# A change to a kernel

A Trainium2 kernel in raw Bass for eight cores. Each change is traced through the code before it is run; then its result is given, and at the end why.

## The inputs

From the reference program:

~~~python
D_MODEL = 1024
BATCH = 1
SEQ = 512
DEPTH = 1
FOX_HEADS = 16
FOX_HEAD_DIM = 64
FOX_WIDTH = FOX_HEADS * FOX_HEAD_DIM
Q_BLOCK = 128
FORGET_BIAS_CENTER = 3.0
GLA_HEADS = 4
GLA_KEY_DIM = D_MODEL // 2
GLA_VAL_DIM = D_MODEL
GLA_HK = GLA_KEY_DIM // GLA_HEADS
GLA_HV = GLA_VAL_DIM // GLA_HEADS
GLA_GATE_RANK = 16
GLA_GATE_NORMALIZER = 16.0
GLA_CHUNK = 64
SPLIT_SIZES = (FOX_WIDTH, FOX_WIDTH, FOX_WIDTH, FOX_HEADS,
               GLA_KEY_DIM, GLA_KEY_DIM, GLA_VAL_DIM, GLA_GATE_RANK, GLA_VAL_DIM,
               D_MODEL, D_MODEL)
IN_COLS = int(sum(SPLIT_SIZES))
SPLIT_POINTS = tuple(int(p) for p in np.cumsum(SPLIT_SIZES)[:-1])
PEER_HEADS = 8
PEER_NKEYS = 128
PEER_N_EXPERTS = PEER_NKEYS * PEER_NKEYS
PEER_QDIM = 256
PEER_HALF = PEER_QDIM // 2
PEER_TOPK = 16
PEER_TOKEN_CHUNK = 128
ALPHA = (2.0 * DEPTH) ** 0.25
BETA = (8.0 * DEPTH) ** -0.25
LN_EPS = 1e-5
RMS_EPS = 1e-6
kernel_name = 'fox_gla_peer_deepnorm_hybrid'
def setup_inputs(seed: int = 0) -> dict:
    key = jax.random.key(seed)
    ks = jax.random.split(key, 20)
    D = D_MODEL
    def nrm(k, shape, scale):
        return jax.random.normal(k, shape, jnp.float32) * scale
    x = nrm(ks[0], (BATCH, SEQ, D), 1.0)
    col_scale = (1.0, 1.0, BETA, 1.0, 1.0, 1.0, BETA, 1.0, 1.0, 1.0, 1.0)
    col_vec = jnp.concatenate([jnp.full((n,), s, jnp.float32) for n, s in zip(SPLIT_SIZES, col_scale)])
    w_in = nrm(ks[1], (DEPTH, D, IN_COLS), D ** -0.5) * col_vec
    b_fgate = FORGET_BIAS_CENTER + nrm(ks[2], (DEPTH, FOX_HEADS), 0.5)
    w_gla_g2 = nrm(ks[3], (DEPTH, GLA_GATE_RANK, GLA_KEY_DIM), GLA_GATE_RANK ** -0.5)
    b_gla_g2 = nrm(ks[4], (DEPTH, GLA_KEY_DIM), 0.1)
    gla_norm_g = 1.0 + nrm(ks[5], (DEPTH, GLA_HV), 0.05)
    w_br_fox = nrm(ks[6], (DEPTH, FOX_WIDTH, D), FOX_WIDTH ** -0.5 * BETA)
    w_br_gla = nrm(ks[7], (DEPTH, GLA_VAL_DIM, D), GLA_VAL_DIM ** -0.5 * BETA)
    w_o = nrm(ks[8], (DEPTH, D, D), D ** -0.5 * BETA)
    ln1_g = 1.0 + nrm(ks[9], (DEPTH, D), 0.05)
    ln1_b = nrm(ks[10], (DEPTH, D), 0.02)
    peer_wq = nrm(ks[11], (DEPTH, D, PEER_HEADS * PEER_QDIM), D ** -0.5)
    peer_subkeys = nrm(ks[12], (DEPTH, PEER_HEADS, 2, PEER_NKEYS, PEER_HALF), PEER_HALF ** -0.5)
    peer_u = nrm(ks[13], (DEPTH, PEER_N_EXPERTS, D), D ** -0.5)
    peer_v = nrm(ks[14], (DEPTH, PEER_N_EXPERTS, D), BETA)
    ln2_g = 1.0 + nrm(ks[15], (DEPTH, D), 0.05)
    ln2_b = nrm(ks[16], (DEPTH, D), 0.02)
    return {'x': x, 'w_in': w_in, 'b_fgate': b_fgate, 'w_gla_g2': w_gla_g2, 'b_gla_g2': b_gla_g2,
            'gla_norm_g': gla_norm_g, 'w_br_fox': w_br_fox, 'w_br_gla': w_br_gla, 'w_o': w_o,
            'ln1_g': ln1_g, 'ln1_b': ln1_b, 'peer_wq': peer_wq, 'peer_subkeys': peer_subkeys,
            'peer_u': peer_u, 'peer_v': peer_v, 'ln2_g': ln2_g, 'ln2_b': ln2_b}
def setup_inputs(seed=0):
    import zlib
    import numpy as np
    out = dict(_drawn_inputs(seed))
    spreads = {}
    factors = {'b_gla_g2': 3.095, 'gla_norm_g': 2.897, 'ln2_b': 2.86}
    for name, (base, spread) in spreads.items():
        noise = np.random.default_rng([zlib.crc32(name.encode()), seed]).standard_normal(out[name].shape)
        drawn = base * np.exp(spread * noise) if base else spread * noise
        out[name] = __import__('jax').numpy.asarray(drawn.astype(out[name].dtype))
    for name, factor in factors.items():
        out[name] = (out[name] * factor).astype(out[name].dtype)
    return out
~~~

## The kernel

This version passes the check below. Parts that the changes do not touch are left out, as marked.

~~~python
from contextlib import ExitStack
import concourse.bass as bass
from concourse import mybir
F32 = mybir.dt.float32
F32R = mybir.dt.float32r
BF16 = mybir.dt.bfloat16
U32 = mybir.dt.uint32
ALU = mybir.AluOpType
ACT = mybir.ActivationFunctionType
AX_X = mybir.AxisListType.X
CORES = 8
P = 128
D = 1024
T = 512
OWN = T // CORES
PAST = T - OWN
TB = T // P
KD = D // P
HALF = 512
COLS = 256
PIECE = KD // 2 * COLS
FOX_HEADS, FOX_DIM = 16, 64
PAIRS = FOX_HEADS // 2
GLA_HEADS, GLA_DK, GLA_DV = 4, 128, 256
SUB = 32
SUBS = OWN // SUB
GATE_NORM = 16.0
RANK = 16
PEER_HEADS, NKEYS, TOPK = 8, 128, 16
HEAD_GROUPS = PEER_HEADS // 2
PICKS = HEAD_GROUPS * TOPK
ALPHA = 2.0 ** 0.25
LN_EPS = 1e-5
RMS_EPS = 1e-6
MASKED = -1e30
LARGEST = 3.0e38
DECAY_CAP = 1e17
KB = 1024
ORDER = [(chunk[:-1], int(chunk[-1])) for chunk in """
    gk0 gq1 fq1 gq0 gk1 fq0 fq2 fk0 fq3 fv0 gog0 gog1 gog2 fk1 gog3 gv0 gv1 fv1 gv2 zg0 gv3 zg1 fk2 zg2 zg3 fk3 bg3
    fv2 bg2 zf0 zf1 bg0 fv3 bg1 zf3 zf2 bf0 bf1 bf2 bf3 wo0 wo1 wo2 wo3 wq0 wq1 wq2 wq3 wq4 wq5 wq6 wq7""".split()]
BY_KEY, BY_ROW, WHOLE = ("gk", "fk"), ("fv",), "wq"
AT = {chunk: n for n, chunk in enumerate(ORDER)}
BY_HALVES = ("bf", "wo")
def pieces():
    order = []
    for name, i in ORDER:
        if name not in BY_HALVES:
            order += [(name, i, 0), (name, i, 1)]
        elif i == 0:
            order += [(name, chunk, half) for half in range(2) for chunk in range(D // COLS)]
    return order
PIECE_ORDER = pieces()
PIECES = len(PIECE_ORDER)
SPLIT_PIECES = 2 * AT[WHOLE, 0]
BEHIND = {
# ... lines 57 to 65 left out
GLA_TURN_BEFORE = 6
EXTRAS = [[(step[:-1], int(step[-1])) for step in BEHIND.get(name + str(i), "").split()] for name, i in ORDER]
def unit_of(name, i, blk=0):
    return (name, 2 * i + blk) if name in BY_KEY + BY_ROW else (name, i if name in ("wo", "wq") else i // 2)
def units():
    begun, first, last = {}, {}, {}
    for n, (name, i, half) in enumerate(PIECE_ORDER):
        for blk in range(2):
            unit = unit_of(name, i, blk)
            begun.setdefault(unit, len(begun))
            first.setdefault(unit, n)
            last[unit] = n
    return begun, first, last
UNIT, FIRST_PIECE, LAST_PIECE = units()
DONE_ORDER = sorted(UNIT, key=lambda unit: (LAST_PIECE[unit], unit[1]))
FOLD_KINDS = ("gog", "zf", "zg", "gv")
GATE_KINDS = ("bf", "bg")
ENDING = [[unit for unit in DONE_ORDER if LAST_PIECE[unit] // 2 == n] for n in range(len(ORDER))]
RING = 4
RAW, MORE_RAW = 6, 4
SPLIT, MORE_SPLIT = 4, 2
RAWS, SPLITS = RAW + MORE_RAW, SPLIT + MORE_SPLIT
GV_END = 2 * AT["gv", 3] + 2
def behind_step(step):
    return 2 * next(n for n, steps in enumerate(EXTRAS) if (step, 0) in steps) + 2
def places(last, count, more):
    held = {s: None for s in range(count)}
    place, before = [], []
    for n in range(last):
        held.update({count + s: GV_END - 1 for s, since in enumerate(more) if since == n})
        s = min(held, key=lambda s: (-1 if held[s] is None else held[s], s))
        place.append(s)
        before.append(held[s])
        held[s] = n
    return place, before
PLACE, BEFORE = places(SPLIT_PIECES + RAWS, RAW,
                       [behind_step("gla_norm") + SPLITS] * 2 + [behind_step("gla_turn") + SPLITS] * 2)
PLACE += range(RAWS, RAWS + PIECES - len(PLACE))
BEFORE += [SPLIT_PIECES - 1] * (PIECES - len(BEFORE))
RAW_KB = [128 + 4 * s for s in range(RAW)] + [192, 104, 84, 88] + [152 + 4 * s for s in range(2 * SPLIT)]
PART, PART_BEFORE = places(SPLIT_PIECES, SPLIT, [GV_END + SPLIT - 1] * MORE_SPLIT)
LEAD = {
    "gq0": 5, "gk1": 0, "fq2": 3, "fk0": 5, "gog0": 5, "gog1": 0, "gog2": 2, "gog3": 6, "gv1": 1, "gv2": 6, "zg0": 5,
    "zg1": 1, "fk2": 5, "zg2": 5, "zg3": 5, "fk3": 6, "bg3": 1, "fv2": 1, "bg2": 6, "zf0": 5, "zf1": 0, "bg0": 6,
    "fv3": 6, "zf3": 6, "zf2": 6, "bf0": 2, "bf2": 3, "bf3": 2, "wo0": 0, "wo1": 2, "wo2": 2, "wo3": 2,
}
SPLIT_AT, done = [], 0
for n, (name, i) in enumerate(ORDER):
    upto = max(done, min(2 * n + 2 + LEAD.get(name + str(i), SPLIT), SPLIT_PIECES))
    SPLIT_AT.append(range(done, upto))
    done = upto
GATHERS = [(group, k) for group in range(HEAD_GROUPS) for k in range(TOPK)]
TILES, TILES_KB, TILE_KB = 14, 64, 8
BATCHES = [(group, first, first + 4) for group in range(HEAD_GROUPS) for first in range(0, TOPK, 4)]
BATCHES[-1:] = [(HEAD_GROUPS - 1, TOPK - 4, TOPK - 2), (HEAD_GROUPS - 1, TOPK - 2, TOPK - 1), (HEAD_GROUPS - 1, TOPK - 1, TOPK)]
MOST = 4
ROUTED_FIRST = 2
ROUTE_BEFORE = {1: 2, 3: 3}
START_WARMING, WARMING = 4, 3
X1_BANK = (7, 5)
WO_BANK = (6, 7, 4, 5)
class Steps:
    def __init__(self, eng, sem):
        self.eng, self.sem, self.total = eng, sem, 0
    def did(self, instruction):
        instruction.then_inc(self.sem, 1)
        self.total += 1
        return self.total
    def then(self, instruction):
        self.did(instruction)
        self.eng.wait_ge(self.sem, self.total)
def decoder_layer(nc, xT, x_rows, x_own, key_bias, w_pieces, w_small, b_fgate, w_g2, b_g2, gla_g, ln1_cols, subkeys,
                  uv_tab, ln2_g, ln2_b, out):
    c8 = nc.dram_tensor("c8_scratch", (FOX_HEADS, T), F32).ap()
    with ExitStack() as ctx:
        ctx.enter_context(nc.allow_non_contiguous_dma(reason="small parameter loads"))
        def sem(name):
            return ctx.enter_context(nc.semaphore(name))
        origin = (nc.sbuf_base + 31) // 32 * 32
        def at(name, shape, dt, kb):
            size = 2 if dt == BF16 else 4
            for n in shape[1:]:
                size *= n
            start = origin + int(kb * KB)
            assert start + size <= 229344, (name, start + size)
            return nc.alloc_sbuf_tensor_at(name, shape, dt, offset=start)
        XRAW = at("xT_raw", [P, KD, T], F32, 0)
        FK = at("fox_kT", [P, PAIRS, T], F32, 0)
        RRAW = at("x_rows_raw", [P, TB, D], F32, 16)
        FV = at("fox_v", [P, TB, D], F32, 16)
        XH = at("xT_hi", [P, KD, T], F32R, 32)
        XL = at("xT_lo", [P, KD, T], F32R, 48)
        RH = at("x_rows_hi", [P, TB, D], F32R, 64)
        RL = at("x_rows_lo", [P, TB, D], F32R, 80)
        pr = [at(f"probs{b}", [P, T], F32, 64 + 2 * b) for b in range(2)]
        PT = [at(f"probsT{b}", [P, TB, P], F32, 68 + 2 * b) for b in range(2)]
        FS = at("foxT_parts", [P, PAIRS, P], F32R, 72)
        ZF = at("fox_gate", [P, D], F32, 76)
        ZG = at("gla_gate", [P, D], F32, 80)
        OG = at("out_gate", [OWN, D], F32, 84)
        GO = at("gla_rows", [OWN, D], F32, 88)
        BR = at("fox_rows_gated", [P, D], F32, 92)
        GK = at("gla_kT", [P, GLA_HEADS, T], F32, 96)
        BS = at("decay_sum", [P, GLA_HEADS, T], F32, 104)
        MG = at("gla_rows_gated", [P, D], F32, 96)
        WR = at("w_o_rows", [P, D], F32, 100)
        gn_row = at("gla_norm_rows", [OWN, GLA_DV], F32, 92)
        squares = at("gla_squares", [OWN, D], F32, 104)
        GS = at("glaT_parts", [P, KD, P], F32R, 108)
# ... lines 175 to 177 left out
        AXS = at("gla_tokens_parts", [P, GLA_HEADS, KD, P], F32R, 112)
        raw = [at(f"piece_raw{s}", [P, PIECE], F32, RAW_KB[s]) for s in range(RAWS)]
        hi = [at(f"piece_hi{s}", [P, PIECE], F32R, 152 + 4 * s if s < SPLIT else 112 + 4 * (s - SPLIT))
              for s in range(SPLITS)]
        lo = [at(f"piece_lo{s}", [P, PIECE], F32R, 168 + 4 * s if s < SPLIT else 120 + 4 * (s - SPLIT))
              for s in range(SPLITS)]
        XS = at("x_own_parts", [P, KD, P], F32R, 184)
        BQ = at("fox_q_blocks", [P, PAIRS, P], F32, 188)
        QR = at("q_rows", [P, D], F32, 192)
        GQR = at("gla_q_rows", [P, HALF], F32, 192)
# ... lines 188 to 197 left out
        ATH = at("gla_scores_hi", [P, TB, COLS], F32R, 96)
        ATL = at("gla_scores_lo", [P, TB, COLS], F32R, 100)
        cb = [at(f"c_rows{b}", [P, T], F32, 196 + 2 * b) for b in range(2)]
        ones = at("ones", [P, T], F32, 196)
        QT = at("q_tilde", [P, GLA_HEADS, OWN], F32, 200)
        QI = at("q_inter", [P, GLA_HEADS, OWN], F32, 201)
        KO = at("k_own", [P, SUBS, GLA_HEADS, OWN], F32, 202)
        fold_tmp = [at(f"fold_lo{b}", [OWN, HALF], F32, 200 + 2 * b) for b in range(2)]
        ident = at("ident", [P, P], F32, 204)
        FF = at("fold", [P, P], F32, 204.5)
        fold_bf = at("fold_bf", [OWN, P], BF16, 205)
        mask_bf = at("mask_bf", [OWN, OWN], BF16, 205.25)
        maskT = at("maskT", [P, OWN], F32, 205.375)
        iota = at("iota", [P, TOPK], F32, 205.625)
        bf_col = at("b_fgate_col", [FOX_HEADS, 1], F32, 205.6875)
        bg_col = at("b_g2_col", [P, GLA_HEADS], F32, 205.71875)
# ... lines 214 to 224 left out
        MS = at("mergedT_parts", [P, KD, P], F32R, 32)
        XN = at("x_own_rows", [P, D], F32, 36)
# ... lines 227 to 232 left out
        XA = at("x1_scaled", [P, HALF], F32, 36)
        Y = at("y", [P, HALF], F32, 38)
        stats2 = at("ln2_stats", [P, 2, 6], F32, 56)
        sk = at("subkeysT", [P, 2 * PEER_HEADS, NKEYS], F32, 0)
        PQ = [at(f"peer_q_rows{b}", [P, HALF], F32, 8 + 2 * b) for b in range(2)]
        qT = [at(f"peer_qT{b}", [P, 2, 2, OWN], F32, 12 + b) for b in range(2)]
        left = at("scores_left", [P, 2, NKEYS], F32, 14)
        cand = at("candidates", [P, TOPK, TOPK], F32, 15)
        cand8 = at("candidates_of_8", [P, 8, 8], F32, 22)
        cleft = at("candidates_left", [P, TOPK * TOPK], F32, 16)
        pick = [at(f"pick{p}", [P, TOPK, TOPK], F32, 17 + p) for p in range(2)]
        top_v = at("top_values", [P, 2, TOPK], F32, 19)
        top_i = at("top_places", [P, 2, TOPK], U32, 19.125)
        top_f = at("top_places_f", [P, 2, TOPK], F32, 19.25)
        best = at("best_values", [P, HEAD_GROUPS, TOPK], F32, 19.375)
        pos = at("best_places", [P, TOPK], U32, 19.625)
        pos_ab = at("best_ab", [P, 2, TOPK], U32, 19.6875)
        pos_f = at("best_ab_f", [P, 2, TOPK], F32, 19.8125)
        exp_ij = at("expert_ij", [P, 2, TOPK], F32, 19.9375)
        expert = at("expert", [P, PICKS], U32, 20.125)
        gate = at("gate", [P, HEAD_GROUPS, TOPK], F32, 20.375)
        gsum = at("gate_sum", [P, HEAD_GROUPS], F32, 20.625)
        dots = at("u_dots", [P, HEAD_GROUPS, TOPK], F32, 20.75)
        coef = at("coefficients", [P, HEAD_GROUPS, TOPK], F32, 21)
        sel = [at(f"select{b}", [P, MOST, OWN], F32, 24 + b) for b in range(2)]
        u_junk = [at(f"u_products{b}", [P, D], F32, (60, 32)[b]) for b in range(2)]
        tiles = [at(f"gathered{s}", [P, 2 * D], F32, TILES_KB + TILE_KB * s) for s in range(TILES)]
        PS = [ctx.enter_context(nc.psum_tensor(f"bank{b}", [P, HALF], F32)) for b in range(8)]
        names = """
            consts_made params_loaded kbias_loaded rows_loaded xh_made xl_made rh_made rl_made xs_made act_step
            dve_step misc_hi misc_lo misc_full misc_copied misc_folded pre_full gg_made ff_ln_made ff_min_made c8_made
            c8_stored g_abs_made g_ln_made g_min_made decay_made hi_made lo_dve lo_pool piece_used past_decay own_diff
            own_exp copied past_keys own_ready gq_full gq_read at_full at0_made ath_made atl_made ax_full axh_made
            axl_made fq_full bq_made s_full sneg_made exp_done p_normed t_full pt_made pv_full foxh_made foxl_made
            fv_made fold_lo fold_done sq_made ssq_var ssq_std gla_normed gates_ready gla_gated gt_full gsh_made
            gsl_made m_made mt_full msh_made msl_made wo_full h1_made z_made late_loaded x1r_full var_made std_made
            x1_made x1t_full sk_loaded qt_full qt_made sc_full sc_read best_made gate_exp idx_made gate_made gelu_made
            sel_made u_used v_used half_stats stats_shared xa_made gn_loaded ln2_loaded ln2_full ln2_made var2_made
            std2_made y_made y_stored x1t_act x1t_dve""".split()
        S = {name: sem(name) for name in names}
        x_loaded = [sem(f"x_loaded{part}") for part in range(4)]
        raw_loaded = [sem(f"raw_loaded{s}") for s in range(max(PLACE) + 1)]
        cb_loaded = [sem(f"cb_loaded{b}") for b in range(2)]
        tile_loaded = [sem(f"tile_loaded{s}") for s in range(TILES)]
        FOLD = {unit: n for n, unit in enumerate(u for u in DONE_ORDER if u[0] in FOLD_KINDS)}
        COPIED = {unit: n for n, unit in enumerate(u for u in DONE_ORDER if u[0] not in FOLD_KINDS + GATE_KINDS + BY_ROW)}
        GATED = {unit: n for n, unit in enumerate(u for u in DONE_ORDER if u[0] in GATE_KINDS)}
        piece_places = raw + wq_more
        def loaded(eng, n):
            earlier = [m for m in range(n) if PLACE[m] == PLACE[n]]
            eng.wait_ge(raw_loaded[PLACE[n]], 16 * (len(earlier) + 1))
        def gathered(eng, n):
            eng.wait_ge(tile_loaded[n % TILES], 16 * (n // TILES + 1))
        def wait_unit(eng, unit):
            eng.wait_ge(S["piece_used"], LAST_PIECE[unit] + 1)
            return PS[UNIT[unit] % RING]
        def wait_read(eng, unit):
            name, i = unit
            if name in FOLD_KINDS:
                eng.wait_ge(S["fold_done"], FOLD[unit] + 1)
            elif name in GATE_KINDS:
                eng.wait_ge(S["m_made"], GATED[unit] + 1)
            elif name in BY_ROW:
                eng.wait_ge(S["fv_made"], i + 1)
            else:
                eng.wait_ge(S["copied"], COPIED[unit] + 1)
        block = ctx.enter_context(nc.Block())
        @block.sync
        def _(sp):
            def after(n):
                if n == 2 * AT["gk", 1] + 1:
                    sp.dma_start(RRAW[:, :, :], x_rows.rearrange("(b p) d -> p b d", p=P)).then_inc(S["rows_loaded"], 16)
                if n == 2 * AT["bf", 3] + 1:
                    sp.wait_ge(S["piece_used"], 2 * AT["fv", 3] + 2)
                    for dst, src in ((XN[0:OWN, :], x_own), (XN[OWN:P, :], x_own), (ln_cols[:, :, :], ln1_cols)):
                        sp.dma_start(dst, src).then_inc(S["late_loaded"], 16)
                    for j, src in enumerate((ln2_g, ln2_b)):
                        sp.dma_start(ln2_rows[:, j, :], src).then_inc(S["ln2_loaded"], 16)
                if n == 2 * AT["wq", 1] + 1:
                    sp.wait_ge(S["s_full"], PAIRS)
                    sp.dma_start(sk[:, :, :], subkeys).then_inc(S["sk_loaded"], 16)
            def load_x(part):
                k = slice(2 * part, 2 * part + 2)
                sp.dma_start(XRAW[:, k, :], xT.rearrange("(k p) t -> p k t", p=P)[:, k, :]).then_inc(x_loaded[part], 16)
            for n in range(PIECES):
                if n == 0:
                    load_x(0)
                elif n == 1:
                    load_x(1)
                    load_x(2)
                elif n == 2:
                    load_x(3)
                    sp.dma_start(w_misc[:, :, :], w_small).then_inc(S["params_loaded"], 16)
                    sp.dma_start(bf_col[:, :], b_fgate).then_inc(S["params_loaded"], 16)
                    sp.dma_start(bg_col[:, :], b_g2).then_inc(S["params_loaded"], 16)
                    sp.dma_start(wg2[:, :], w_g2).then_inc(S["params_loaded"], 16)
                    sp.dma_start(kbias[:, :], key_bias.to_broadcast([FOX_HEADS, T])).then_inc(S["kbias_loaded"], 16)
                if BEFORE[n] is not None:
                    if PLACE[n] >= RAW + 2 and BEFORE[n] == GV_END - 1:
                        sp.wait_ge(S["gt_full"], 1)
                    elif PLACE[n] >= RAW and BEFORE[n] == GV_END - 1:
                        sp.wait_ge(S["sq_made"], GLA_HEADS)
                        sp.wait_ge(S["bq_made"], 3)
                    elif PLACE[n] < RAWS and BEFORE[n] < SPLIT_PIECES:
                        sp.wait_ge(S["lo_dve"], BEFORE[n] + 1)
                        sp.wait_ge(S["lo_pool"], BEFORE[n] + 1)
                    else:
                        sp.wait_ge(S["piece_used"], BEFORE[n] + 1)
                sp.dma_start(piece_places[PLACE[n]][:, :], w_pieces[n, :, :]).then_inc(raw_loaded[PLACE[n]], 16)
                after(n)
            sp.wait_ge(S["y_made"], 1)
            sp.dma_start(out.rearrange("t (h c) -> h t c", h=2), Y[:, :]).then_inc(S["y_stored"], 16)
            sp.wait_ge(S["y_stored"], 16)
        SHARE = 5 * COLS // 2
        CONSTS = 10 + 1 + 3 + 2 + 3
        ONE_MADE = 7
        @block.gpsimd
        def _(pool):
            made = Steps(pool, S["consts_made"])
            made.did(pool.memset(ident[:, :], 0.0))
            made.did(pool.memset(FF[:, :], 0.0))
            made.did(pool.memset(fold_bf[:, :], 0.0))
            made.did(pool.memset(mask_bf[:, :], 0.0))
            made.did(pool.memset(maskT[:, :], 1.0))
            made.did(pool.memset(ones[:, :], 1.0))
            made.did(pool.memset(one_col[:, :], 1.0))
            made.did(pool.memset(eps_col[:, :], LN_EPS))
            made.did(pool.memset(BS[:, :, OWN:OWN + 1], 0.0))
            made.then(pool.memset(ff_sum[:, OWN:OWN + 1], 0.0))
            def diagonal(m, base, cols):
                return pool.affine_select(out=m[:, :], in_=m[:, :], compare_op=ALU.not_equal, fill=1.0, base=base,
                                          pattern=[[-1, cols]], channel_multiplier=1)
            made.did(diagonal(ident, 0, P))
            for base in (0, OWN, -OWN):
                made.then(diagonal(FF, base, P))
            for base in (0, OWN):
                made.then(diagonal(fold_bf, base, P))
            made.did(pool.affine_select(out=mask_bf[:, :], in_=mask_bf[:, :], compare_op=ALU.is_ge, fill=MASKED,
                                        base=0, pattern=[[-1, OWN]], channel_multiplier=1))
            made.did(pool.affine_select(out=maskT[0:OWN, :], in_=maskT[0:OWN, :], compare_op=ALU.is_ge, fill=0.0,
                                        base=0, pattern=[[1, OWN]], channel_multiplier=-1))
            made.did(pool.iota(iota[:, :], pattern=[[1, TOPK]], base=0, channel_multiplier=0,
                               allow_small_or_imprecise_dtypes=True))
            assert made.total == CONSTS
            for n in range(SPLIT_PIECES):
                pool.wait_ge(S["hi_made"], n + 1)
                r, s = raw[PLACE[n]], PART[n]
                pool.tensor_tensor(lo[s][:, SHARE:], r[:, SHARE:], hi[s][:, SHARE:].bitcast(F32), ALU.subtract
                                   ).then_inc(S["lo_pool"], 1)
                if n == 2 * AT["fk", 0]:
                    pool.wait_ge(S["misc_full"], 1)
                    pool.memset(BQ[:, :, :], 0.0).then_inc(S["bq_made"], 1)
            for n, (g, k) in enumerate(GATHERS):
                if n < TILES:
                    here = [RAW_KB.index(kb) for kb in range(TILES_KB + TILE_KB * n, TILES_KB + TILE_KB * (n + 1), 4) if kb in RAW_KB]
                    last = max([m for m in range(PIECES) if PLACE[m] in here] + [SPLIT_PIECES - 1])
                    pool.wait_ge(S["piece_used"], last + 1)
                else:
                    pool.wait_ge(S["v_used"], n - TILES + 1)
                if k == 0 or (g, k) == (0, 8):
                    pool.wait_ge(S["idx_made"], 1 if (g, k) == (0, 0) else g + 2)
                place = expert[:, g * TOPK + k:g * TOPK + k + 1]
                pool.indirect_dma_start(out=tiles[n % TILES][:, :], out_offset=None, in_=uv_tab,
                                        in_offset=bass.IndirectOffsetOnAxis(ap=place, axis=0)
                                        ).then_inc(tile_loaded[n % TILES], 16)
        @block.scalar
        def _(act):
            steps = Steps(act, S["act_step"])
            def round_piece(n):
                loaded(act, n)
                if PART_BEFORE[n] is not None:
                    act.wait_ge(S["piece_used"], PART_BEFORE[n] + 1)
                act.activation(hi[PART[n]][:, :], raw[PLACE[n]][:, :], ACT.Copy).then_inc(S["hi_made"], 1)
            act.wait_ge(S["consts_made"], ONE_MADE)
            act.activation(spare[:, :], one_col[:, :], ACT.Copy)
            for k in range(KD):
                act.wait_ge(x_loaded[k // 2], 16)
                act.activation(XH[:, k, :], XRAW[:, k, :], ACT.Copy).then_inc(S["xh_made"], 1)
                if k == 1:
                    round_piece(0)
                if k == 5:
                    round_piece(1)
            round_piece(2)
# ... lines 416 to 420 left out
            def load_c(u):
                for e in range(2):
                    act.dma_start(cb[u % 2][e * OWN:(e + 1) * OWN, :], c8[2 * u + e:2 * u + e + 1, :].to_broadcast([OWN, T])
                                  ).then_inc(cb_loaded[u % 2], 16)
            def evacuate(name, i):
# ... lines 426 to 446 left out
                elif name in FOLD_KINDS:
# ... lines 448 to 452 left out
                    act.activation(fold_tmp[f % 2][:, :], bank[OWN:P, :], ACT.Copy,
                                   scale=GLA_DK ** -0.5 if name == "gv" else 1.0).then_inc(S["fold_lo"], 1)
            def extra(name, i):
                if name == "misc":
# ... lines 457 to 519 left out
                elif name == "values":
                    act.wait_ge(S["pv_full"], i + 1)
                    for e in range(2):
                        r = slice(e * OWN, (e + 1) * OWN)
                        ins = act.activation(FS[r, i, 0:OWN], PS[6 + i % 2][r, r], ACT.Copy)
                    ins.then_inc(S["foxh_made"], 1)
                elif name == "gla_norm":
                    act.dma_start(gn_row[:, :], gla_g.to_broadcast([OWN, GLA_DV])).then_inc(S["gn_loaded"], 16)
# ... lines 528 to 570 left out
            def behind(chunk):
                for unit in ENDING[chunk]:
                    evacuate(*unit)
                for e in EXTRAS[chunk]:
                    extra(*e)
# ... lines 576 to 580 left out
            def gate_exp(g):
                act.wait_ge(S["best_made"], g + 1)
                act.activation(gate[:, g, :], gate[:, g, :], ACT.Exp, accum_out=gsum[:, g:g + 1]
                               ).then_inc(S["gate_exp"], 1)
# ... lines 585 to 589 left out
            for b, (g, first, end) in enumerate(BATCHES):
                if b in ROUTE_BEFORE:
                    gate_exp(ROUTE_BEFORE[b])
                act.wait_ge(S["u_used"], g * TOPK + end)
                act.activation(coef[:, g, first:end], dots[:, g, first:end], ACT.Gelu).then_inc(S["gelu_made"], 1)
            act.wait_ge(S["gelu_made"], len(BATCHES))
            act.activation(spare[:, :], one_col[:, :], ACT.Sqrt)
            act.wait_ge(S["half_stats"], 1)
# ... lines 598 to 601 left out
        def _(pe):
            BY_NUMBER = {n: unit for unit, n in UNIT.items()}
            def unit_bank(unit, piece):
                n = UNIT[unit]
                if n >= RING and FIRST_PIECE[unit] == piece:
                    wait_read(pe, BY_NUMBER[n - RING])
                return PS[n % RING]
            def by_key(n, name, i, half):
                s = PART[n]
                for blk in range(2):
                    bank = unit_bank((name, 2 * i + blk), n)
                    for kk in range(4):
                        k, c = 4 * half + kk, slice(kk * COLS + blk * P, kk * COLS + (blk + 1) * P)
                        for part, (w, x) in enumerate(((hi, XH), (hi, XL), (lo, XH))):
                            mm = pe.matmul(bank[:, :], w[s][:, c], x[:, k, :], start=(k == 0 and part == 0),
                                           stop=(k == KD - 1 and part == 2))
                mm.then_inc(S["piece_used"], 1)
# ... lines 619 to 648 left out
            OPERAND = {"gq": XS, "fq": XS, "gog": XS, "zf": XS, "zg": XS, "bf": FS, "bg": GS, "wo": MS}
# ... lines 650 to 675 left out
            READY = {"gq": ("xs_made", 2), "gv": ("axl_made", TB), "bf": ("foxl_made", PAIRS // 2), "bg": ("gsl_made", 1)}
# ... lines 677 to 831 left out
            for n in range(PIECES):
# ... lines 833 to 852 left out
                elif name == WHOLE:
                    own_whole(n, name, i, half)
                else:
                    own(n, name, i, half)
                if n % 2:
                    for e in EXTRAS[n // 2]:
                        extra(*e)
            for n in range(len(UNIT) - RING, len(UNIT)):
                wait_read(pe, BY_NUMBER[n])
            pe.wait_ge(S["ln2_loaded"], 32)
            for j in range(2):
                for half in range(2):
                    mm = pe.matmul(PS[1 + j][half * OWN:(half + 1) * OWN, :], maskT[0:1, :],
                                   ln2_rows[0:1, j, half * HALF:(half + 1) * HALF], start=True, stop=True)
                mm.then_inc(S["ln2_full"], 1)
            pe.wait_ge(S["xa_made"], 2)
            pe.matmul(PS[0][:, :], ident[:, :], XA[:, :], start=True, stop=False, skip_group_check=True)
            for b, (g, first, end) in enumerate(BATCHES):
                pe.wait_ge(S["sel_made"], b + 1)
                for k in range(first, end):
                    n = g * TOPK + k
                    gathered(pe, n)
                    for half in range(2):
                        mm = pe.matmul(PS[0][half * OWN:(half + 1) * OWN, :], sel[b % 2][:, k - first, :],
                                       tiles[n % TILES][:, D + half * HALF:D + (half + 1) * HALF], start=False,
                                       stop=n == len(GATHERS) - 1, skip_group_check=True)
                    mm.then_inc(S["v_used"], 1)
        @block.vector
        def _(dve):
            steps = Steps(dve, S["dve_step"])
            def rest(n):
                dve.wait_ge(S["hi_made"], n + 1)
                s = PART[n]
                dve.tensor_tensor(lo[s][:, 0:SHARE], raw[PLACE[n]][:, 0:SHARE], hi[s][:, 0:SHARE].bitcast(F32), ALU.subtract
                                  ).then_inc(S["lo_dve"], 1)
            for k in range(KD):
                dve.wait_ge(S["xh_made"], k + 1)
                dve.tensor_tensor(XL[:, k, :], XRAW[:, k, :], XH[:, k, :].bitcast(F32), ALU.subtract
                                  ).then_inc(S["xl_made"], 1)
                if k in (1, 5):
# ... lines 893 to 897 left out
            def add_parts(unit, dst, scale=1.0):
                f = FOLD[unit]
                bank = wait_unit(dve, unit)
                dve.wait_ge(S["fold_lo"], f + 1)
                dve.scalar_tensor_tensor(out=dst, in0=bank[0:OWN, :], scalar=scale, in1=fold_tmp[f % 2][:, :], op0=ALU.mult,
                                         op1=ALU.add).then_inc(S["fold_done"], 1)
                dve.wait_ge(S["fold_done"], f + 1)
            def evacuate(name, i):
                c = slice(i * HALF, (i + 1) * HALF)
                if name == "fv":
                    bank = wait_unit(dve, (name, i))
# ... lines 909 to 917 left out
                elif name in GATE_KINDS:
                    bank = wait_unit(dve, (name, i))
                    dve.wait_ge(S["gates_ready"], {"bg": 2, "bf": 3}[name])
                    rows, z = {"bg": (MG, ZG), "bf": (BR, ZF)}[name]
                    dve.tensor_tensor(rows[:, c], bank[:, :], z[:, c], ALU.mult).then_inc(S["m_made"], 1)
            def extra(name, i):
                if name == "misc_fold":
# ... lines 925 to 937 left out
                    dve.scalar_tensor_tensor(out=ff_sum[:, OWN:], in0=ff_sum[:, OWN:], scalar=float(FOX_DIM) ** 0.5,
                                             in1=kbias[:, OWN:], op0=ALU.mult, op1=ALU.add).then_inc(S["c8_made"], 1)
                elif name == "pre":
                    for h in range(GLA_HEADS):
# ... lines 942 to 961 left out
                elif name == "gla_decay":
# ... lines 963 to 973 left out
                    dve.wait_ge(S["own_exp"], 1)
                    dve.tensor_tensor(QI[:, :, :], QI[:, :, :], q, ALU.mult).then_inc(S["own_ready"], 1)
                    dve.wait_ge(S["own_exp"], 3)
                    dve.scalar_tensor_tensor(out=QT[:, :, :], in0=QT[:, :, :], scalar=DECAY_CAP, in1=q, op0=ALU.min,
                                             op1=ALU.mult).then_inc(S["gq_read"], 1)
                    for h in range(GLA_HEADS):
                        wait_read(dve, ("gk", h))
                    for a in range(SUBS):
                        ins = dve.scalar_tensor_tensor(out=KO[:, a, :, :], in0=KO[:, a, :, :], scalar=DECAY_CAP,
                                                       in1=GK[:, :, 0:OWN], op0=ALU.min, op1=ALU.mult)
                    ins.then_inc(S["own_ready"], 1)
                    dve.wait_ge(S["past_decay"], 1)
                    dve.tensor_tensor(BS[:, :, OWN:], BS[:, :, OWN:], GK[:, :, OWN:], ALU.mult).then_inc(S["past_keys"], 1)
                elif name == "gla_scores":
                    dve.wait_ge(S["at_full"], 1)
# ... lines 989 to 1017 left out
                elif name == "exp":
                    b = i % 2
                    dve.wait_ge(S["exp_done"], i + 1)
                    steps.then(dve.reciprocal(rinv[b][:, :], rsum[b][:, :]))
                    dve.tensor_scalar(pr[b][:, :], pr[b][:, :], rinv[b][:, 0:1], None, ALU.mult).then_inc(S["p_normed"], 1)
                elif name == "values":
                    dve.wait_ge(S["foxh_made"], i + 1)
                    for e in range(2):
                        r = slice(e * OWN, (e + 1) * OWN)
                        ins = dve.tensor_tensor(FS[r, i, OWN:P], PS[6 + i % 2][r, r], FS[r, i, 0:OWN].bitcast(F32), ALU.subtract)
                    ins.then_inc(S["foxl_made"], 1)
                elif name == "gla_norm":
                    dve.wait_ge(S["sq_made"], GLA_HEADS)
                    dve.tensor_scalar(ssq[:, :], ssq[:, :], 1.0 / GLA_DV, RMS_EPS, ALU.mult, ALU.add).then_inc(S["ssq_var"], 1)
                    dve.wait_ge(S["ssq_std"], 1)
                    steps.then(dve.reciprocal(ssq[:, :], ssq[:, :]))
                    dve.wait_ge(S["gn_loaded"], 16)
                    for h in range(GLA_HEADS):
                        c = slice(h * GLA_DV, (h + 1) * GLA_DV)
                        dve.scalar_tensor_tensor(out=GO[:, c], in0=GO[:, c], scalar=ssq[:, h:h + 1], in1=gn_row[:, :],
                                                 op0=ALU.mult, op1=ALU.mult).then_inc(S["gla_normed"], 1)
                elif name == "gates" and i == 0:
                    dve.wait_ge(S["gla_normed"], GLA_HEADS)
                    dve.wait_ge(S["gates_ready"], 1)
                    dve.tensor_tensor(GO[:, :], GO[:, :], OG[:, :], ALU.mult).then_inc(S["gla_gated"], 1)
                elif name == "gla_turn":
                    dve.wait_ge(S["gsh_made"], 1)
# ... lines 1045 to 1051 left out
                elif name == "wo_fold":
# ... lines 1053 to 1055 left out
                    dve.scalar_tensor_tensor(out=H1[:, c], in0=XN[:, c], scalar=ALPHA, in1=PS[WO_BANK[i]][:, 0:COLS],
                                             op0=ALU.mult, op1=ALU.add).then_inc(S["h1_made"], 1)
                    dve.wait_ge(S["h1_made"], i + 1)
                    steps.did(dve.bn_stats(stats[:, i, :], H1[:, c]))
                elif name == "x1":
                    moments(stats, "var_made", "std_made")
                    for half in range(2):
                        c = slice(half * HALF, (half + 1) * HALF)
                        dve.tensor_scalar(X1[:, c], H1[:, c], mv[:, 0:1], rstd[:, 0:1], ALU.subtract, ALU.mult
                                          ).then_inc(S["z_made"], 1)
                    dve.wait_ge(S["x1t_full"], 2)
                    for k in range(KD // 2, KD):
                        kk = k - KD // 2
                        dve.tensor_scalar(X1T[:, k, :], PS[5][:, kk * OWN:(kk + 1) * OWN], ln_cols[:, 0, k:k + 1],
                                          ln_cols[:, 1, k:k + 1], ALU.mult, ALU.add).then_inc(S["x1t_dve"], 1)
                elif name == "peer_scores" and i < ROUTED_FIRST:
                    route(i)
            def moments(parts, var_sem, std_sem):
                dve.wait_ge(S["dve_step"], steps.total)
                dve.bn_aggr(mv[:, :], parts[:, :, :].rearrange("p a s -> p (a s)")).then_inc(S[var_sem], 1)
                dve.wait_ge(S[std_sem], 1)
                steps.then(dve.reciprocal(rstd[:, :], rstd[:, :]))
            def route(g):
                sc = [PS[4 + g % 2][:, a * NKEYS:(a + 1) * NKEYS] for a in range(2)]
                c = cand[:, :, :].rearrange("p a b -> p (a b)")
                bv = best[:, g, :]
                def done(step):
                    dve.wait_ge(S["dve_step"], step)
                def decode(first, last, wide):
                    k, keys = slice(first, last), slice(0, wide)
                    shape = [P, last - first, wide]
                    done(steps.total)
                    dve.tensor_scalar(pos_ab[:, 0, k], pos[:, k], wide.bit_length() - 1, None, ALU.logical_shift_right)
                    steps.then(dve.tensor_scalar(pos_ab[:, 1, k], pos[:, k], wide - 1, None, ALU.bitwise_and))
                    steps.then(dve.tensor_copy(pos_f[:, :, k], pos_ab[:, :, k]))
                    marked = [steps.did(dve.tensor_tensor(
                        pick[a][:, k, keys], pos_f[:, a, k].unsqueeze(2).to_broadcast(shape),
                        iota[:, keys].unsqueeze(1).to_broadcast(shape), ALU.is_equal)) for a in range(2)]
                    picked = []
                    for a in range(2):
                        done(marked[a])
                        picked.append(steps.did(dve.tensor_tensor(pick[a][:, k, keys], pick[a][:, k, keys],
                                                                  top_f[:, a, keys].unsqueeze(1).to_broadcast(shape), ALU.mult)))
                    for a in range(2):
                        done(picked[a])
                        ins = dve.tensor_reduce(exp_ij[:, a, k], pick[a][:, k, keys], AX_X, ALU.add)
                    steps.then(ins)
                    dve.scalar_tensor_tensor(out=expert[:, g * TOPK + first:g * TOPK + last], in0=exp_ij[:, 0, k],
                                             scalar=float(NKEYS), in1=exp_ij[:, 1, k], op0=ALU.mult, op1=ALU.add
                                             ).then_inc(S["idx_made"], 1)
                def pair(wide):
                    shape = [P, wide, wide]
                    return steps.did(dve.tensor_tensor(
                        cand[:, 0:wide, 0:wide] if wide == TOPK else cand8[:, :, :],
                        top_v[:, 0, 0:wide].unsqueeze(2).to_broadcast(shape),
                        top_v[:, 1, 0:wide].unsqueeze(1).to_broadcast(shape), ALU.add))
                dve.wait_ge(S["sc_full"], g + 1)
                found = [steps.did(dve.max(top_v[:, a, 0:8], sc[a])) for a in range(2)]
                done(found[0])
                dve.max_index(top_i[:, 0, 0:8], top_v[:, 0, 0:8], sc[0])
                done(found[1])
                if g == 0:
                    paired = pair(8)
                    placed = steps.did(dve.max_index(top_i[:, 1, 0:8], top_v[:, 1, 0:8], sc[1]))
                    c8 = cand8[:, :, :].rearrange("p a b -> p (a b)")
                    done(paired)
# ... lines 1122 to 1126 left out
                    decode(0, 8, 8)
                else:
                    steps.did(dve.max_index(top_i[:, 1, 0:8], top_v[:, 1, 0:8], sc[1]))
                for a in range(2):
                    ins = dve.match_replace(left[:, a, :], top_v[:, a, 0:8], sc[a], -LARGEST)
                ins.then_inc(S["sc_read"], 1)
                dve.wait_ge(S["sc_read"], g + 1)
                for a in range(2):
                    ins = dve.max(top_v[:, a, 8:16], left[:, a, :])
                steps.then(ins)
                paired = pair(TOPK)
                for a in range(2):
                    ins = dve.max_index(top_i[:, a, 8:16], top_v[:, a, 8:16], left[:, a, :])
                placed = steps.did(ins)
                done(paired)
                found = steps.did(dve.max(bv[:, 0:8], c))
# ... lines 1143 to 1150 left out
                decode(8 if g == 0 else 0, TOPK, TOPK)
                dve.tensor_scalar(gate[:, g, :], bv, bv[:, 0:1], None, ALU.subtract).then_inc(S["best_made"], 1)
            def behind(chunk):
                name, i = ORDER[chunk]
                if (name, i) == ("fv", 0):
                    dve.wait_ge(S["rl_made"], TB)
                for unit in ENDING[chunk]:
                    evacuate(*unit)
                for e in EXTRAS[chunk]:
                    extra(*e)
# ... lines 1161 to 1165 left out
            def normalise(g):
                dve.wait_ge(S["gate_exp"], g + 1)
                steps.then(dve.reciprocal(gsum[:, g:g + 1], gsum[:, g:g + 1]))
                dve.tensor_scalar(gate[:, g, :], gate[:, g, :], gsum[:, g:g + 1], None, ALU.mult).then_inc(S["gate_made"], 1)
            def weigh(b):
                g, first, end = BATCHES[b]
# ... lines 1172 to 1182 left out
                if b >= 2:
                    before = BATCHES[b - 2]
                    dve.wait_ge(S["v_used"], before[0] * TOPK + before[2])
                shape = [P, end - first, OWN]
                dve.tensor_tensor(sel[b % 2][:, 0:end - first, :], coef[:, g, first:end].unsqueeze(2).to_broadcast(shape),
                                  FF[:, 0:OWN].unsqueeze(1).to_broadcast(shape), ALU.mult).then_inc(S["sel_made"], 1)
            for g in range(ROUTED_FIRST):
                normalise(g)
            dve.wait_ge(S["x1_made"], 2)
            for half in range(2):
                r, c = slice(half * OWN, (half + 1) * OWN), slice(half * HALF, (half + 1) * HALF)
                dve.tensor_scalar(XA[r, :], X1[r, c], ALPHA, None, ALU.mult).then_inc(S["xa_made"], 1)
            for b in range(len(BATCHES)):
                if b in ROUTE_BEFORE:
                    route(ROUTE_BEFORE[b])
                    normalise(ROUTE_BEFORE[b])
                weigh(b)
            dve.wait_ge(S["v_used"], len(GATHERS))
            dve.bn_stats(stats2[:, 0, :], PS[0][:, :]).then_inc(S["half_stats"], 1)
            dve.wait_ge(S["half_stats"], 1)
# ... lines 1203 to 1208 left out
            dve.scalar_tensor_tensor(out=Y[:, :], in0=Y[:, :], scalar=rstd[:, :], in1=lb2[:, :], op0=ALU.mult,
                                     op1=ALU.add).then_inc(S["y_made"], 1)
def kernel(**inputs):
    import numpy as np
    import concourse.bacc as bacc
    from concourse.bass_utils import run_bass_kernel_spmd as run
    def arr(name):
        return np.asarray(inputs[name])[0]
# ... lines 1217 to 1251 left out
    args = [nc.dram_tensor(f"in_{name}", a.shape, mybir.dt.from_np(a.dtype), kind="ExternalInput").ap()
            for name, a in per_core[0].items()]
    out = nc.dram_tensor("out_0", (OWN, D), F32, kind="ExternalOutput").ap()
# ... lines 1255 to 1258 left out
~~~

## The check

Each version is built for the chip and then run in the instruction-level simulator with its race detector on. The run must end, and the outputs must be finite and agree with the reference within bounds. A version can fail by a data race, a semaphore race, a deadlock, NaN or inf, wrong values, a read of memory that it has not written, or a refusal by the build. The simulator fills memory that was never written with NaN and refuses most reads of bytes that still belong to an earlier tile.

## Change 1, to the kernel above

~~~diff
--- before.py
+++ after.py
@@ -117,7 +117,7 @@
 GATHERS = [(group, k) for group in range(HEAD_GROUPS) for k in range(TOPK)]
 TILES, TILES_KB, TILE_KB = 14, 64, 8
 BATCHES = [(group, first, first + 4) for group in range(HEAD_GROUPS) for first in range(0, TOPK, 4)]
-BATCHES[-1:] = [(HEAD_GROUPS - 1, TOPK - 4, TOPK - 2), (HEAD_GROUPS - 1, TOPK - 2, TOPK - 1), (HEAD_GROUPS - 1, TOPK - 1, TOPK)]
+APART = len(GATHERS) - 4
 MOST = 4
 ROUTED_FIRST = 2
 ROUTE_BEFORE = {1: 2, 3: 3}
@@ -137,6 +137,7 @@
 def decoder_layer(nc, xT, x_rows, x_own, key_bias, w_pieces, w_small, b_fgate, w_g2, b_g2, gla_g, ln1_cols, subkeys,
                   uv_tab, ln2_g, ln2_b, out):
     c8 = nc.dram_tensor("c8_scratch", (FOX_HEADS, T), F32).ap()
+    uv_rows = uv_tab.rearrange("e (h d) -> (e h) d", h=2)
     with ExitStack() as ctx:
         ctx.enter_context(nc.allow_non_contiguous_dma(reason="small parameter loads"))
         def sem(name):
@@ -250,6 +251,8 @@
         pos_f = at("best_ab_f", [P, 2, TOPK], F32, 19.8125)
         exp_ij = at("expert_ij", [P, 2, TOPK], F32, 19.9375)
         expert = at("expert", [P, PICKS], U32, 20.125)
+        twice = at("expert_ij_twice", [P, 2, len(GATHERS) - APART], F32, 26)
+        row_of = at("row_of_u_and_v", [P, 2, len(GATHERS) - APART], U32, 26.125)
         gate = at("gate", [P, HEAD_GROUPS, TOPK], F32, 20.375)
         gsum = at("gate_sum", [P, HEAD_GROUPS], F32, 20.625)
         dots = at("u_dots", [P, HEAD_GROUPS, TOPK], F32, 20.75)
@@ -274,6 +277,7 @@
         raw_loaded = [sem(f"raw_loaded{s}") for s in range(max(PLACE) + 1)]
         cb_loaded = [sem(f"cb_loaded{b}") for b in range(2)]
         tile_loaded = [sem(f"tile_loaded{s}") for s in range(TILES)]
+        v_loaded = [sem(f"v_loaded{s}") for s in range(len(GATHERS) - APART)]
         FOLD = {unit: n for n, unit in enumerate(u for u in DONE_ORDER if u[0] in FOLD_KINDS)}
         COPIED = {unit: n for n, unit in enumerate(u for u in DONE_ORDER if u[0] not in FOLD_KINDS + GATE_KINDS + BY_ROW)}
         GATED = {unit: n for n, unit in enumerate(u for u in DONE_ORDER if u[0] in GATE_KINDS)}
@@ -283,6 +287,11 @@
             eng.wait_ge(raw_loaded[PLACE[n]], 16 * (len(earlier) + 1))
         def gathered(eng, n):
             eng.wait_ge(tile_loaded[n % TILES], 16 * (n // TILES + 1))
+        def gathered_v(eng, n):
+            if n >= APART:
+                eng.wait_ge(v_loaded[n - APART], 16)
+            else:
+                gathered(eng, n)
         def wait_unit(eng, unit):
             eng.wait_ge(S["piece_used"], LAST_PIECE[unit] + 1)
             return PS[UNIT[unit] % RING]
@@ -392,9 +401,18 @@
                 if k == 0 or (g, k) == (0, 8):
                     pool.wait_ge(S["idx_made"], 1 if (g, k) == (0, 0) else g + 2)
                 place = expert[:, g * TOPK + k:g * TOPK + k + 1]
-                pool.indirect_dma_start(out=tiles[n % TILES][:, :], out_offset=None, in_=uv_tab,
-                                        in_offset=bass.IndirectOffsetOnAxis(ap=place, axis=0)
-                                        ).then_inc(tile_loaded[n % TILES], 16)
+                if n < APART:
+                    pool.indirect_dma_start(out=tiles[n % TILES][:, :], out_offset=None, in_=uv_tab,
+                                            in_offset=bass.IndirectOffsetOnAxis(ap=place, axis=0)
+                                            ).then_inc(tile_loaded[n % TILES], 16)
+                else:
+                    pool.indirect_dma_start(out=tiles[n % TILES][:, 0:D], out_offset=None, in_=uv_rows,
+                                            in_offset=bass.IndirectOffsetOnAxis(ap=row_of[:, 0, n - APART:n - APART + 1], axis=0)
+                                            ).then_inc(tile_loaded[n % TILES], 16)
+            for n in range(APART, len(GATHERS)):
+                pool.indirect_dma_start(out=tiles[n % TILES][:, D:], out_offset=None, in_=uv_rows,
+                                        in_offset=bass.IndirectOffsetOnAxis(ap=row_of[:, 1, n - APART:n - APART + 1], axis=0)
+                                        ).then_inc(v_loaded[n - APART], 16)
         @block.scalar
         def _(act):
             steps = Steps(act, S["act_step"])
@@ -871,7 +889,7 @@
                 pe.wait_ge(S["sel_made"], b + 1)
                 for k in range(first, end):
                     n = g * TOPK + k
-                    gathered(pe, n)
+                    gathered_v(pe, n)
                     for half in range(2):
                         mm = pe.matmul(PS[0][half * OWN:(half + 1) * OWN, :], sel[b % 2][:, k - first, :],
                                        tiles[n % TILES][:, D + half * HALF:D + (half + 1) * HALF], start=False,
@@ -1100,6 +1118,14 @@
                         done(picked[a])
                         ins = dve.tensor_reduce(exp_ij[:, a, k], pick[a][:, k, keys], AX_X, ALU.add)
                     steps.then(ins)
+                    if g == HEAD_GROUPS - 1:
+                        ends = slice(TOPK - (len(GATHERS) - APART), TOPK)
+                        for h in range(2):
+                            ins = dve.tensor_scalar(twice[:, h, :], exp_ij[:, 1, ends], 2.0, float(h), ALU.mult, ALU.add)
+                        steps.then(ins)
+                        for h in range(2):
+                            dve.scalar_tensor_tensor(out=row_of[:, h, :], in0=exp_ij[:, 0, ends], scalar=2.0 * NKEYS,
+                                                     in1=twice[:, h, :], op0=ALU.mult, op1=ALU.add)
                     dve.scalar_tensor_tensor(out=expert[:, g * TOPK + first:g * TOPK + last], in0=exp_ij[:, 0, k],
                                              scalar=float(NKEYS), in1=exp_ij[:, 1, k], op0=ALU.mult, op1=ALU.add
                                              ).then_inc(S["idx_made"], 1)
~~~

### Trace

1. The hunks, in order.
   - `BATCHES[-1:] = ...` goes and `APART = len(GATHERS) - 4` comes. The last batch stays (3, 12, 16).
   - `uv_rows` is a DRAM view of `uv_tab` with half-rows.
   - `twice` (F32, 26 KB) and `row_of` (U32, 26.125 KB) are new SBUF tensors of shape [P, 2, 4].
   - Four semaphores `v_loaded` are new.
   - `gathered_v` is a new wait helper.
   - Pool: gathers 60 to 63 fetch only columns 0:D through `row_of[:, 0]`. A second loop fetches columns D: through `row_of[:, 1]`.
   - PE: `gathered` becomes `gathered_v`.
   - DVE `decode`: for g = 3, four extra instructions fill `twice` and `row_of`.

2. Batches. `len(GATHERS)` is 4 * 16 = 64, so `APART` is 60. `BATCHES` has 16 entries, where it had 15 + 3 = 18. Batch 0 is (0, 0, 4), batch 8 is (2, 0, 4) and batch 15 is (3, 12, 16). ACT issues one Gelu per batch and then waits `S["gelu_made"], len(BATCHES)`, which is 16 against 16. PE waits `b + 1` up to 16, and `weigh` increments `sel_made` once per batch. `ROUTE_BEFORE` {1: 2, 3: 3} names batches 1 and 3, whose bounds do not change. The widest batch is 4 = `MOST`, so `sel` [P, 4, 64] holds it. For b = 15 the reuse wait uses batch 13 = (3, 4, 8), giving 3 * 16 + 8 = 56, which is the v count when that batch is finished. Part of `weigh` is left out.

3. The view. `"e (h d) -> (e h) d"` with h = 2 turns rows of 2048 elements into pairs of 1024. The steps are 2048 for e and 1024 for h, which merge into one step of 1024. Expert e has its u at row 2e and its v at 2e + 1, provided that the table holds u first. PE reads v at `D + half * HALF`, which agrees. The shape of `uv_tab` is set in `kernel`, which is partly left out; whole-row gathers fill `tiles` [P, 2 * D] from it. Row indices reach 32767.

4. Values in `row_of`. `twice[:, h, :]` = 2j + h, and `row_of` = i * 256 + 2j + h = 2(128i + j) + h. For i = 127, j = 127, h = 1 this is 32512 + 254 + 1 = 32767, the last row. All values are far below 2^24, where the Trainium skill's page on VectorE says fp32 computation stays exact. An F32 result written to U32 is the conversion that `expert` also receives.

5. Which picks does `ends` name? It is slice(12, 16). For g = 3, `decode(8 if g == 0 else 0, TOPK, TOPK)` runs once with first = 0 and last = 16, so both reduces have filled `exp_ij[:, :, 12:16]`. Gather n = 60 is (3, 12), so column n - APART = 0 belongs to pick 12, and n = 63 takes column 3, pick 15. The pairing holds.

6. Order on DVE. The second reduce carries the `steps.then(ins)` increment and wait. The page on VectorE warns that a same-engine read after a write needs a semaphore. Is it present for each new read? `exp_ij` is read after `steps.then(ins)`. The first reduce precedes the second in the strict FIFO, and the wait covers the second one's completion. `twice` is written for h = 0 and 1, and `steps.then(ins)` follows before `row_of` reads it. The two `row_of` writes carry no increment, and the next DVE instruction writes `expert` and increments `idx_made`. Does that increment cover the two writes before it? They are earlier instructions of the same in-order datapath, and the page describes a drain before the next operation starts. The increment is attached to that later engine instruction, so it stands behind both writes. No DVE instruction reads `row_of`.

7. Pool's wait before reading `row_of`. At (3, 0), n = 48, it waits `idx_made` >= 5. The increments are two for g = 0 and one each for g = 1, 2, 3, hence 5. The fifth is the one after the `row_of` writes, and gathers 60 to 63 come later in Pool's program.

8. Slots. n = 60, 61, 62, 63 take slots 4, 5, 6, 7. For n = 60 Pool waits `v_used` >= 47, so gather 46, the slot's earlier tenant, has been read by PE. For n = 63 it waits for 50, which covers gather 49. The second loop has no wait of its own. Could it overwrite columns D: of an earlier tenant? Pool has already passed `v_used` >= 50, above 47, 48, 49 and 50, so all four old halves are consumed. The old u halves fed the coefficients that PE needed before those v products, so they were read earlier too.

9. Completion counts. Slot 4 receives gathers 4, 18, 32, 46 and 60, so 5 * 16 = 80, and `gathered` asks 16 * (60 // 14 + 1) = 80. The v half adds to `v_loaded[n - APART]`, not to `tile_loaded`. Each `v_loaded` has one DMA and a wait for 16. The page on DMA says that only the full count means all data landed, and that DMAs in flight should not share a semaphore. Here they do not.

10. PE's readers. For n < 60 `gathered_v` falls to `gathered`. For n >= 60 it waits for the v half and reads only columns D: onward. The u half is written to columns 0:D, disjoint bytes. DVE's dot product stands in the left-out part of `weigh`; `u_junk` is [P, D], so a read of D columns is expected, but the line is not printed.

11. Deadlock. U gather 63 needs `v_used` >= 50, reached in batch 12 = (3, 0, 4), which uses gathers 48 to 51. Gather 51 itself needed `v_used` >= 38. The four v gathers wait for nothing new. Batch 15 needs u from gathers 60 to 63 and then their v halves, all already issued by Pool. There is no cycle.

12. Memory at 26 KB. `sel` has buffers of 4 * 64 * 4 = 1024 bytes at 24 and 25, ending at 26 exactly. `twice` takes 32 bytes from 26, and `row_of` takes 32 bytes from 26.125. `cand8` ends at 22.25, and `coef` at 21.25. `FV` and `RRAW` cover 16 to 32, but g = 3 is routed in the batch loop, long after attention; `sk` is loaded only after `s_full` = 8, and `sel` overlays `FV` on the same terms. `u_junk` lies at 60 and 32, and `tiles` start at 64. Several late buffers, such as `lb2`, are in left-out lines; their addresses cannot be checked.

13. Semaphores and operands. The names list holds 107 entries. With 4 + 16 + 2 + 14 + 4 the total is 147. The new DVE operands are [P, 4] in SBUF, all starting at partition 0, with immediate scalars. The indirect DMAs are on the Pool queue with one U32 offset per partition, and the destination rows are 4096 contiguous bytes. The accumulation in `PS[0]` still stops at n = 63.

14. Weighing. Counts, slots, indices and waits all close on printed lines. The riskiest new access is the unguarded v gather into columns D: of slots 4 to 7, closed by the earlier `pool.wait_ge(S["v_used"], n - TILES + 1)` reaching 50. What remains open is an unseen tensor at 26 KB and the unseen u read in `weigh`. The forecast is a pass.

Verdict before the run: it passes the check (chance of passing: 84 in 100).

### Result

The version passed the check. It also gave the right result on a Trainium2 chip.

## Why change 1 passed

A near version failed with a semaphore race:

~~~text
SemaphoreRace: DVE (I-4848) waits for semaphore $233 tile_loaded4 >= 80, which can be met by Pool (I-989) (incremented it to 80) and also by Pool (I-1004) (incremented it to 96): on hardware the wait may pass after either.
~~~

From that version to this one:

~~~diff
--- before.py
+++ after.py
@@ -278,4 +278,5 @@
         cb_loaded = [sem(f"cb_loaded{b}") for b in range(2)]
         tile_loaded = [sem(f"tile_loaded{s}") for s in range(TILES)]
+        v_loaded = [sem(f"v_loaded{s}") for s in range(len(GATHERS) - APART)]
         FOLD = {unit: n for n, unit in enumerate(u for u in DONE_ORDER if u[0] in FOLD_KINDS)}
         COPIED = {unit: n for n, unit in enumerate(u for u in DONE_ORDER if u[0] not in FOLD_KINDS + GATE_KINDS + BY_ROW)}
@@ -288,5 +289,8 @@
             eng.wait_ge(tile_loaded[n % TILES], 16 * (n // TILES + 1))
         def gathered_v(eng, n):
-            eng.wait_ge(tile_loaded[n % TILES], 16 * (n // TILES + (2 if n >= APART else 1)))
+            if n >= APART:
+                eng.wait_ge(v_loaded[n - APART], 16)
+            else:
+                gathered(eng, n)
         def wait_unit(eng, unit):
             eng.wait_ge(S["piece_used"], LAST_PIECE[unit] + 1)
@@ -409,5 +413,5 @@
                 pool.indirect_dma_start(out=tiles[n % TILES][:, D:], out_offset=None, in_=uv_rows,
                                         in_offset=bass.IndirectOffsetOnAxis(ap=row_of[:, 1, n - APART:n - APART + 1], axis=0)
-                                        ).then_inc(tile_loaded[n % TILES], 16)
+                                        ).then_inc(v_loaded[n - APART], 16)
         @block.scalar
         def _(act):
~~~

Gathers 60 to 63 each become two DMAs, one for u and one for v, and Pool puts no completion wait between the two. The easy break is counting both on one slot's semaphore.

The near version did so. For n = 60 it put the v increment on `tile_loaded[n % TILES]`, slot 4. That semaphore stands at 4 * 16 = 64 from gathers 4, 18, 32 and 46. The u half brings it to 80 and the v half to 96, and DVE waits for `tile_loaded4 >= 80`. The message says that I-989 or I-1004 can meet this wait; they are likely the u and v gathers. The Trainium skill's DMA page gives the hardware reason: a DMA's 16 increments come from independent engines, so part of u's and part of v's can fill the 80 while u bytes are missing.

Here v goes to `v_loaded[n - APART]`, which has one DMA and one wait, `eng.wait_ge(v_loaded[n - APART], 16)`. `tile_loaded4` ends at 80. The rule comes from the message and that page.

Overwriting is closed by `pool.wait_ge(S["v_used"], n - TILES + 1)`: n = 63 requires 50, which covers old tenants 46 to 49 before any v gather is issued. `row_of` is written before the fifth `idx_made`, for which Pool waits at n = 48.

The trace in hindsight. The forecast was right. Steps 9 and 10 decided it: 5 * 16 = 80 on `tile_loaded`, a separate 16 on `v_loaded`, and disjoint halves of the tile. 

Step 6 rested partly on the drain, which the VectorE page says is no data-visibility fence. The result gives no sign of trouble with the two `row_of` writes behind the next `idx_made` increment. Steps 10 and 12 left open the u read in `weigh` and the unseen buffers near 26 KB. The simulator's pass settles both for the check, and the correct chip result supports them. The near message confirms a DVE wait for `tile_loaded4 >= 80`.

To carry over. When one DMA per buffer is split into two in flight with separate consumers, each waiting only for its own half, check that each half has its own semaphore, since the increments of one can meet the wait meant for the other. Then check that the earlier slot-reuse wait also covers the late half.
